# A change to a kernel

A Trainium2 kernel in Tile. Each change is traced through the code before it is run; then its result is given, and at the end why.

## The reference

~~~python
import jax, jax.numpy as jnp
from jax import lax
import numpy as np
D_MODEL = 1024
BATCH = 1
SEQ = 1024
DEPTH = 1
CHUNK = 64
N_META = 16
Q_BLOCK = 128
HEAD_DIM = 64
N_HEADS_FOX = 8
N_HEADS_SB = 8
WIDTH_FOX = N_HEADS_FOX * HEAD_DIM
WIDTH_SB = N_HEADS_SB * HEAD_DIM
D_FF = 2816
CONV_WIDTH = 3
EPS = 1e-6
SPLIT_SIZES = (WIDTH_FOX, WIDTH_FOX, WIDTH_FOX, N_HEADS_FOX,
               WIDTH_SB, WIDTH_SB, WIDTH_SB, D_MODEL, D_MODEL)
PROJ_WIDTH = sum(SPLIT_SIZES)
SPLIT_POINTS = tuple(sum(SPLIT_SIZES[:i + 1]) for i in range(len(SPLIT_SIZES) - 1))
kernel_name = "hybrid_fox_stickbreak_convffn_block"
def rms_norm(x, g):
    xf = x.astype(jnp.float32)
    y = xf * lax.rsqrt(jnp.mean(xf * xf, axis=-1, keepdims=True) + EPS)
    return (y * g.astype(jnp.float32)).astype(x.dtype)
def _split_heads(t, n_heads):
    b, l, _ = t.shape
    return t.reshape(b, l, n_heads, HEAD_DIM).transpose(0, 2, 1, 3)
def _merge_heads(t):
    b, h, l, d = t.shape
    return t.transpose(0, 2, 1, 3).reshape(b, l, h * d)
def forgetting_attention(q, k, v, log_f):
    seq_len = q.shape[2]
    scale = HEAD_DIM ** -0.5
    c = jnp.cumsum(log_f, axis=-1)
    outs = []
    for start in range(0, seq_len, Q_BLOCK):
        end = min(start + Q_BLOCK, seq_len)
        s = jnp.einsum('bhqd,bhkd->bhqk', q[:, :, start:end], k[:, :, :end],
                       preferred_element_type=jnp.float32) * scale
        s = s + c[:, :, start:end, None] - c[:, :, None, :end]
        t_pos = jnp.arange(start, end)[:, None]
        s_pos = jnp.arange(end)[None, :]
        s = jnp.where(s_pos <= t_pos, s, -jnp.inf)
        p = jax.nn.softmax(s, axis=-1)
        outs.append(jnp.einsum('bhqk,bhkd->bhqd', p.astype(v.dtype), v[:, :, :end]))
    return jnp.concatenate(outs, axis=2)
def stick_breaking_attention(q, k, v):
    seq_len = q.shape[2]
    scale = HEAD_DIM ** -0.5
    outs = []
    for start in range(0, seq_len, Q_BLOCK):
        end = min(start + Q_BLOCK, seq_len)
        z = jnp.einsum('bhqd,bhkd->bhqk', q[:, :, start:end], k[:, :, :end],
                       preferred_element_type=jnp.float32) * scale
        t_pos = jnp.arange(start, end)[:, None]
        s_pos = jnp.arange(end)[None, :]
        causal = s_pos < t_pos
        log_keep = jnp.where(causal, jax.nn.log_sigmoid(-z), 0.0)
        later = lax.cumsum(log_keep, axis=3, reverse=True) - log_keep
        a = jnp.where(causal, jnp.exp(jax.nn.log_sigmoid(z) + later), 0.0)
        outs.append(jnp.einsum('bhqk,bhkd->bhqd', a.astype(v.dtype), v[:, :, :end]))
    return jnp.concatenate(outs, axis=2)
def causal_depthwise_conv(u, w, b):
    seq_len = u.shape[1]
    up = jnp.pad(u, ((0, 0), (CONV_WIDTH - 1, 0), (0, 0)))
    out = b.astype(u.dtype)
    for i in range(CONV_WIDTH):
        out = out + w[i] * up[:, i:i + seq_len]
    return out
def setup_inputs(seed: int = 0) -> dict:
    key = jax.random.key(seed)
    ks = jax.random.split(key, 13)
    x = jax.random.normal(ks[0], (BATCH, SEQ, D_MODEL), jnp.float32)
    meta_tokens = jax.random.normal(ks[1], (N_META, D_MODEL), jnp.float32)
    norm_gains = 1.0 + 0.05 * jax.random.normal(ks[2], (DEPTH, 4, D_MODEL), jnp.float32)
    w_in = jax.random.normal(ks[3], (DEPTH, D_MODEL, PROJ_WIDTH), jnp.float32) * D_MODEL ** -0.5
    b_forget = jax.random.uniform(ks[4], (DEPTH, N_HEADS_FOX), jnp.float32, minval=1.0, maxval=6.0)
    w_o_fox = jax.random.normal(ks[5], (DEPTH, WIDTH_FOX, D_MODEL), jnp.float32) * WIDTH_FOX ** -0.5
    w_o_sb = jax.random.normal(ks[6], (DEPTH, WIDTH_SB, D_MODEL), jnp.float32) * WIDTH_SB ** -0.5
    w_out = jax.random.normal(ks[7], (DEPTH, D_MODEL, D_MODEL), jnp.float32) * D_MODEL ** -0.5
    w_up = jax.random.normal(ks[8], (DEPTH, D_MODEL, 2 * D_FF), jnp.float32) * D_MODEL ** -0.5
    conv_w = jax.random.normal(ks[9], (DEPTH, CONV_WIDTH, 2 * D_FF), jnp.float32) * CONV_WIDTH ** -0.5
    conv_b = 0.02 * jax.random.normal(ks[10], (DEPTH, 2 * D_FF), jnp.float32)
    w_down = jax.random.normal(ks[11], (DEPTH, D_FF, D_MODEL), jnp.float32) * D_FF ** -0.5
    return {"x": x, "meta_tokens": meta_tokens, "norm_gains": norm_gains, "w_in": w_in,
            "b_forget": b_forget, "w_o_fox": w_o_fox, "w_o_sb": w_o_sb, "w_out": w_out,
            "w_up": w_up, "conv_w": conv_w, "conv_b": conv_b, "w_down": w_down}
def reference(x, meta_tokens, norm_gains, w_in, b_forget, w_o_fox, w_o_sb, w_out,
              w_up, conv_w, conv_b, w_down):
    batch = x.shape[0]
    meta = jnp.broadcast_to(meta_tokens[None].astype(x.dtype), (batch, N_META, D_MODEL))
    h = jnp.concatenate([meta, x], axis=1)
    for layer in range(DEPTH):
        xn = rms_norm(h, norm_gains[layer, 0])
        proj = xn @ w_in[layer]
        q_a, k_a, v_a, f_a, q_b, k_b, v_b, g_a, g_b = jnp.split(proj, SPLIT_POINTS, axis=-1)
        log_f = jax.nn.log_sigmoid((f_a + b_forget[layer]).astype(jnp.float32))
        o_a = forgetting_attention(_split_heads(q_a, N_HEADS_FOX), _split_heads(k_a, N_HEADS_FOX),
                                   _split_heads(v_a, N_HEADS_FOX), log_f.transpose(0, 2, 1))
        o_b = stick_breaking_attention(_split_heads(q_b, N_HEADS_SB), _split_heads(k_b, N_HEADS_SB),
                                       _split_heads(v_b, N_HEADS_SB))
        y_a = _merge_heads(o_a) @ w_o_fox[layer]
        y_b = _merge_heads(o_b) @ w_o_sb[layer]
        mixed = (jax.nn.sigmoid(g_a) * y_a + jax.nn.sigmoid(g_b) * y_b) @ w_out[layer]
        h = h + rms_norm(mixed, norm_gains[layer, 1])
        xn = rms_norm(h, norm_gains[layer, 2])
        u = causal_depthwise_conv(xn @ w_up[layer], conv_w[layer], conv_b[layer])
        u_gate, u_val = jnp.split(u, 2, axis=-1)
        ffn = (jax.nn.gelu(u_gate, approximate=True) * u_val) @ w_down[layer]
        h = h + rms_norm(ffn, norm_gains[layer, 3])
    return h[:, N_META:]
_drawn_inputs = setup_inputs
def setup_inputs(seed=0):
    import zlib
    import numpy as np
    out = dict(_drawn_inputs(seed))
    spreads = {}
    factors = {'conv_b': 3.51}
    for name, (base, spread) in spreads.items():
        noise = np.random.default_rng([zlib.crc32(name.encode()), seed]).standard_normal(out[name].shape)
        drawn = base * np.exp(spread * noise) if base else spread * noise
        out[name] = __import__('jax').numpy.asarray(drawn.astype(out[name].dtype))
    for name, factor in factors.items():
        out[name] = (out[name] * factor).astype(out[name].dtype)
    return out
~~~

## The kernel

This version passes the check below. Parts that the changes do not touch are left out, as marked.

~~~python
from contextlib import ExitStack
import numpy as np
import concourse.bass as bass
import concourse.tile as tile
from concourse import mybir
from concourse._compat import with_exitstack
F32 = mybir.dt.float32
F32R = mybir.dt.float32r
BF16 = mybir.dt.bfloat16
AF = mybir.ActivationFunctionType
ALU = mybir.AluOpType
AX = mybir.AxisListType
PSUM = bass.MemoryType.PSUM
DRAM = bass.MemoryType.DRAM
P = 128
D = 1024
KT = 8
NM = 16
NX = 1024
L = NM + NX
A0 = 14
NA = L - A0
NH = 8
DH = 64
DFF = 2816
# ... lines 26 to 32 stand in the diff
    w = -(-n // k)
    w += w % 2
# ... lines 35 to 42 stand in the diff
    cp = ctx.enter_context(tc.tile_pool(name="cst", bufs=1))
# ... lines 44 to 55 stand in the diff
    nc.sync.dma_start(cb, conv)
    bfs = cp.tile([NH, 1], F32, name="bfs")
    nc.sync.dma_start(bfs, bfg)
    eps = cp.tile([P, 1], F32, name="eps")
    nc.vector.memset(eps, EPS)
    one1 = cp.tile([P, 1], F32, name="one1")
    nc.vector.memset(one1, 1.0)
    one_sq = cp.tile([P, P], F32, name="one_sq")
    nc.vector.memset(one_sq, 1.0)
    identb = cp.tile([P, P], BF16, name="identb")
    nc.vector.tensor_copy(identb, ident)
    maskb = cp.tile([P, 2, P], BF16, name="maskb")
    nc.vector.tensor_copy(maskb[:, 0, :], cs[:, P : 2 * P])
    nc.vector.tensor_copy(maskb[:, 1, :], cs[:, 2 * P : 3 * P])
    def sub(eng, dst, a, hi):
# ... lines 71 to 81 stand in the diff
    def products(ps, hi, lo, xs, k0, k1, n0, n1):
        xh, xl = xs
        for k in range(k0, k1):
            for s, (w, x) in enumerate(((hi, xh), (hi, xl), (lo, xh))):
                nc.tensor.matmul(
                    ps,
                    w[:, k * P : (k + 1) * P],
                    x[:, k - k0, n0:n1],
                    start=(k == k0 and s == 0),
                    stop=(k == k1 - 1 and s == 2),
                )
    def rstd_row(sqs, w, sb, psp, tag, name):
        n = -(-w // P)
        ps = psp.tile([P, 512], F32, tag=tag, name=f"rp_{name}")
# ... lines 96 to 102 stand in the diff
        nc.vector.reciprocal(rt[:, :n], rt[:, :n])
        dg = sb.tile([P, 4, P], F32, tag="diag", bufs=1, name=f"dg_{name}")
        nc.vector.tensor_tensor(dg[:, :n, :], ident.unsqueeze(1).to_broadcast([P, n, P]),
                                rt[:, :n].unsqueeze(2).to_broadcast([P, n, P]), op=ALU.mult)
        pr = psp.tile([P, 512], F32, tag=tag, name=f"rr_{name}")
        f0 = w // P
        nc.tensor.matmul(pr[:, : f0 * P], one_sq, dg[:, :f0, :].rearrange("p a b -> p (a b)"), start=True, stop=True)
        if f0 < n:
            nc.tensor.matmul(pr[:, f0 * P : w], one_sq, dg[:, f0, f0 * P - at[f0] :], start=True, stop=True)
        return pr[:, :w]
    od = [[dr.tile([P, NA], F32, name=f"od{b}{p}") for p in range(4)] for b in range(2)]
    gd = [dr.tile([P, NA], F32, name=f"gd{i}") for i in range(16)]
    hd = [dr.tile([P, KT, n1 - n0], F32, name=f"hd{i}") for i, (n0, n1) in enumerate(PCA)]
    cd = dr.tile([NH, 2, L], F32, name="cd")
    px = ExitStack()
    xp = px.enter_context(tc.tile_pool(name="xp", reuse_waits="tile", bufs=1, side="right"))
    with ExitStack() as pa:
        xs = []
# ... lines 121 to 174 stand in the diff
        for i in range(2):
            t = ap1.tile([48, 256], F32R, name=f"ptm{i}")
            nc.vector.memset(f(t), 0.0)
            ptm.append(t)
            t = ap1.tile([66, L], F32R, name=f"qb{i}")
            nc.vector.memset(f(t[64:66, :]), 1.0)
            qb.append(t)
            t = ap1.tile([48, 2, 2, DH], F32R, name=f"vm{i}")
            nc.vector.memset(f(t), 0.0)
            vms.append(t)
        smini = [ap1.tile([2, NH, NM], F32, name=f"smini{b}") for b in range(2)]
        vmini = [ap1.tile([P, DH], F32, name=f"vmini{b}") for b in range(2)]
        def v_pair(b, p):
            hi, lo = load_w(wv[b * 4 + p], KT * P, f"v{b}{p}")
            vt = ap1.tile([P, L], F32, tag="vt", name=f"vt{b}{p}")
            for i, (n0, n1) in enumerate(PCS):
                ps = pl.tile([P, 512], F32, tag="lin", name=f"pv{b}{p}{i}")
# ... lines 192 to 194 left out
            for g in range(2):
                pt = psT.tile([P, 4, 2, DH], F32, tag="tr", name=f"vtr{b}{p}{g}")
                for j in range(4):
                    c0 = NM + (4 * g + j) * P
# ... lines 199 to 202 left out
            pt = psT.tile([P, 4, 2, DH], F32, tag="tr", name=f"vtm{b}{p}")
            nc.tensor.transpose(pt[0:NM, 0, :, :].rearrange("p a b -> p (a b)"), vt[:, 0:NM], ident)
            vm = vms[p % 2]
            src = pt[0:NM, 0, :, :]
# ... lines 207 to 212 left out
            for hh in range(2):
                h = 2 * p + hh
                nc.sync.dma_start(vmini[b][NM * h : NM * (h + 1), :], st[:, hh, :])
            return vv, vm
        def qk_head(b, h):
            hi, lo = load_w(wqk[b * NH + h], KT * P, f"qk{b}{h}")
            q2 = ap2.tile([P, L], F32R, tag="q2", name=f"q2{b}{h}")
            k1 = ap2.tile([P, L], F32R, tag="k1", name=f"k1{b}{h}")
            k2 = ap2.tile([66, L], F32R, tag="k2", name=f"k2{b}{h}")
            sc = -0.125 if b == 0 else 0.125
            for i, (n0, n1) in enumerate(PCS):
                ps = pl.tile([P, 512], F32, tag="lin", name=f"pq{b}{h}{i}")
                w = n1 - n0
                products(ps[:, :w], hi, lo, xs[i], 0, KT, 0, w)
                nc.scalar.activation(q2[0:DH, n0:n1], ps[0:DH, :w], AF.Copy, scale=sc)
                nc.vector.scalar_tensor_tensor(q2[DH:P, n0:n1], ps[0:DH, :w], sc, f(q2[0:DH, n0:n1]),
                                               op0=ALU.mult, op1=ALU.subtract)
                nc.scalar.copy(k1[DH:P, n0:n1], ps[DH:P, :w])
# ... lines 231 to 237 stand in the diff
            return q2, k1, q2[0:DH, :], k2[0:DH, :]
        def scores(b, ps, q2, k1, q1, k2, t0, tn, s0, s1, diag):
            n = s1 - s0
            nc.tensor.matmul(ps[:tn, :n], q2[:, t0 : t0 + tn], k1[:, s0:s1], start=True, stop=False)
            nc.tensor.matmul(ps[:tn, :n], q1[:, t0 : t0 + tn], k2[:, s0:s1], start=False, stop=not diag)
            if diag:
                nc.tensor.matmul(ps[:, n - P : n], identb, maskb[:, b, :], start=False, stop=True)
        def weights_of(b, h, qk, i):
# ... lines 246 to 258 stand in the diff
                pss.append(ps)
                scores(b, ps, q2, k1, q1, k2, t0, P, s0, s1, s1 == w)
                if i == 0:
                    scores(b, ps[:, 256:272], q2, k1, q1, k2, A0, 2, 0, NM, False)
                    nc.scalar.copy(smini[b][:, h, :], ps[0:2, 256:272])
                if b == 0:
                    nc.vector.tensor_reduce(mx[:, k : k + 1], ps[:, :n], axis=AX.X, op=ALU.min)
                else:
                    nc.scalar.activation(kp[:, s0:s1], ps[:, :n], AF.Sigmoid, scale=-1.0)
                    nc.scalar.activation(pr[:, s0:s1], ps[:, :n], AF.Sigmoid)
            if b == 0:
                m = mx[:, 0:1]
                if len(pcs) > 1:
                    m = mx[:, 3:4]
                    nc.vector.tensor_reduce(m, mx[:, 0 : len(pcs)], axis=AX.X, op=ALU.min)
                for k, (s0, s1) in enumerate(pcs):
# ... lines 275 to 287 left out
        def attention(b, h, qk, vv, vm):
            p, hh = h // 2, h % 2
            for c in range(4):
                prs = [weights_of(b, h, qk, 2 * c + tb) for tb in range(2)]
                po = psO.tile([P, 256], F32, tag="o", name=f"po{b}{h}{c}")
                tm = psT.tile([P, 512], F32, tag="tr", name=f"tm{b}{h}{c}")
                for tb in range(2):
                    nc.tensor.transpose(tm[0:NM, tb * P : (tb + 1) * P], prs[tb][:, 0:NM], ident)
                pm = ptm[c % 2]
                nc.scalar.copy(pm[0:NM, :], tm[0:NM, 0:256])
                nc.vector.tensor_tensor(pm[32:48, :], tm[0:NM, 0:256], f(pm[0:NM, :]), op=ALU.subtract)
                nc.tensor.matmul(po, vm[:, hh, :, :].rearrange("p a b -> p (a b)"), pm, start=True, stop=False)
                for g in range(c + 1):
                    last = g == c
                    tl = [(2 * g, 0), (2 * g, 1)] + ([] if last else [(2 * g + 1, 0)]) + [(2 * g + 1, 1)]
                    tr = psT.tile([P, 512], F32, tag="tr", name=f"tr{b}{h}{c}{g}")
                    for x, (j, tb) in enumerate(tl):
# ... lines 305 to 311 stand in the diff
                        vj = vv[:, 2 * g + j, hh, :, :].rearrange("p a b -> p (a b)")
                        for s in range(2):
# ... lines 314 to 322 stand in the diff
                    mini(b)
        def mini(b):
            s = smini[b]
            w = ap1.tile([2, NH, NM], F32, name=f"mw{b}")
            nc.vector.tensor_tensor(
                s, s, minim[:, b * NM : (b + 1) * NM].unsqueeze(1).to_broadcast([2, NH, NM]), op=ALU.add)
            if b == 0:
                m = ap1.tile([2, NH], F32, name="mm")
                nc.vector.tensor_reduce(m, s, axis=AX.X, op=ALU.min)
                nc.vector.tensor_tensor(s, s, m.unsqueeze(2).to_broadcast([2, NH, NM]), op=ALU.subtract)
                nc.scalar.activation(w, s, AF.Exp, scale=-1.0)
                nc.vector.tensor_reduce(m, w, axis=AX.X, op=ALU.add)
                nc.vector.reciprocal(m, m)
                nc.vector.tensor_tensor(w, w, m.unsqueeze(2).to_broadcast([2, NH, NM]), op=ALU.mult)
# ... lines 337 to 354 left out
            for h in range(NH):
                nc.sync.dma_start(od[b][h // 2][(h % 2) * DH : (h % 2 + 1) * DH, 0:2], o[:, h, :])
        def gate(x):
            i = x // 2 + 8 * (x % 2)
            hi, lo = load_w(wg[i], KT * P, f"g{i}")
            st = xp.tile([P, NA], F32, tag="gst", bufs=1, name=f"gst{i}")
            for k, (n0, n1) in enumerate(PCS):
                m0 = max(n0, A0)
                w = n1 - m0
                ps = pl.tile([P, 512], F32, tag="lin", name=f"pg{i}{k}")
                products(ps[:, :w], hi, lo, xs[k], 0, KT, m0 - n0, n1 - n0)
                nc.vector.tensor_copy(st[:, m0 - A0 : n1 - A0], ps[:, :w])
            nc.sync.dma_start(gd[i], st)
        heads = [(b, h) for b in range(2) for h in range(NH)]
        def prep(x):
            b, h = heads[x]
            if h % 2 == 0:
# ... lines 372 to 377 stand in the diff
            if x + 1 < len(heads):
                nxt = prep(x + 1)
            if x < len(heads) - LATE:
                gate(x)
    with ExitStack() as pc:
        x2p = pc.enter_context(tc.tile_pool(name="x2p", reuse_waits="tile", bufs=1))
        def x2_tile(i, t, dt, name):
            return x2p.tile([P, KT, PCA[i][1] - PCA[i][0]], dt, tag=f"x{t}{i}", name=f"{name}{i}")
        with ExitStack() as pb:
            with ExitStack() as pb1:
                ga = pb1.enter_context(tc.tile_pool(name="ga", reuse_waits="tile", bufs=2))
                psB = pb1.enter_context(tc.tile_pool(name="psB", reuse_waits="tile", bufs=2, space=PSUM))
                os2 = []
                for i, (n0, n1) in enumerate(PCA):
                    oh, ol = x2_tile(i, "h", F32R, "oh"), x2_tile(i, "l", F32R, "ol")
                    os2.append((oh, ol))
# ... lines 394 to 401 left out
                mp = pb.enter_context(tc.tile_pool(name="mp", reuse_waits="tile", bufs=1, side="right"))
                mh = [mp.tile([P, KT, n1 - n0], F32R, name=f"mh{i}") for i, (n0, n1) in enumerate(PCA)]
                ml = [mp.tile([P, KT, n1 - n0], F32R, name=f"ml{i}") for i, (n0, n1) in enumerate(PCA)]
                for o in range(KT):
                    hi, lo = load_w(wo[o], KT * P, f"o{o}")
                    gs = []
# ... lines 408 to 412 left out
                    for i, (n0, n1) in enumerate(PCA):
                        w = n1 - n0
                        for b in range(2):
                            ps = psB.tile([P, 512], F32, tag=f"y{b}", name=f"y{o}{i}{b}")
                            oh, ol = os2[i]
                            products(ps[:, :w], hi, lo,
                                     (oh[:, 4 * b : 4 * b + 4, :], ol[:, 4 * b : 4 * b + 4, :]),
                                     4 * b, 4 * b + 4, 0, w)
                            nc.vector.tensor_tensor(gs[b][:, n0:n1], ps[:, :w], gs[b][:, n0:n1], op=ALU.mult)
                        m = gs[0][:, n0:n1]
                        nc.vector.tensor_tensor(m, m, gs[1][:, n0:n1], op=ALU.add)
                        nc.scalar.copy(mh[i][:, o, :], m)
                        nc.gpsimd.tensor_tensor(ml[i][:, o, :], m, f(mh[i][:, o, :]), op=ALU.subtract)
            hp = pb.enter_context(tc.tile_pool(name="hp", reuse_waits="tile", bufs=1))
            psN = pb.enter_context(tc.tile_pool(name="psN", reuse_waits="tile", bufs=2, space=PSUM))
            x2 = [None] * len(PCA)
            WMX = max(n1 - n0 for n0, n1 in PCA)
# ... lines 430 to 479 stand in the diff
        acc = [accp.tile([P, NX], F32, name=f"acc{o}") for o in range(KT)]
        NB = NX // 2
        def up_tile(k):
            cv = []
            for s in range(2):
                x = 2 * k + s
                hi, lo = load_w(wup[x], KT * P, f"u{x}")
                u = up.tile([P, NA], F32, tag="u", name=f"u{x}")
                for i, (n0, n1) in enumerate(PCA):
                    ps = pl.tile([P, 512], F32, tag="lin", name=f"pu{x}{i}")
                    products(ps[:, : n1 - n0], hi, lo, x2[i], 0, KT, 0, n1 - n0)
                    nc.scalar.copy(u[:, n0:n1], ps[:, : n1 - n0])
                c = (up if s == 0 else accp).tile([P, NX], F32, tag=f"c{s}", bufs=2 - s, name=f"c{x}")
                nc.vector.tensor_scalar(c, u[:, 2:NA], cb[:, x, 2:3], cb[:, x, 3:4], op0=ALU.mult, op1=ALU.add)
                nc.vector.scalar_tensor_tensor(c, u[:, 1 : NA - 1], cb[:, x, 1:2], c, op0=ALU.mult, op1=ALU.add)
                nc.vector.scalar_tensor_tensor(c, u[:, 0 : NA - 2], cb[:, x, 0:1], c, op0=ALU.mult, op1=ALU.add)
                cv.append(c)
            nc.scalar.activation(cv[0], cv[0], AF.Gelu_apprx_tanh)
            nc.vector.tensor_tensor(cv[1], cv[0], cv[1], op=ALU.mult)
            gh = up.tile([P, NX], F32R, tag="gh", bufs=6, name=f"gh{k}")
            gl = up.tile([P, NX], F32R, tag="gl", bufs=6, name=f"gl{k}")
# ... lines 501 to 518 stand in the diff
                        nc.vector.tensor_tensor(a, ps, a, op=ALU.add)
        pend = None
        k0 = 0
        for gi, n in enumerate(GROUPS):
            gs = []
# ... lines 524 to 550 stand in the diff
                turn(o).tensor_tensor(a, a, hr[:, o, :], op=ALU.add)
                nc.sync.dma_start(out[o, :, c0:c1], a)
def _blocks(w):
    k, n = w.shape
    return np.ascontiguousarray(
        w.reshape(k // P, P, n // P, P).transpose(2, 1, 0, 3)).reshape(n // P, P, k)
def _layout(x, meta_tokens, norm_gains, w_in, b_forget, w_o_fox, w_o_sb, w_out, w_up, conv_w, conv_b, w_down):
    wi = w_in[0]
    cols = np.split(wi, np.cumsum([512, 512, 512, 8, 512, 512, 512, 1024, 1024])[:-1], axis=1)
    qa, ka, va, fa, qb, kb, vb, ga, gb = cols
# ... lines 561 to 567 stand in the diff
    r["bfg"] = b_forget[0].reshape(NH, 1)
    r["wg"] = _blocks(np.concatenate([ga, gb], axis=1))
    r["wo"] = _blocks(np.concatenate([w_o_fox[0], w_o_sb[0]], axis=0))
    r["wout"] = _blocks(w_out[0])
    r["wup"] = _blocks(w_up[0].reshape(D, 2, NK, P).transpose(0, 2, 1, 3).reshape(D, 2 * DFF))
    r["wdn"] = _blocks(w_down[0])
# ... lines 574 to 594 stand in the diff
    laid = _layout(**{k: np.asarray(v) for k, v in inputs.items()})
    nc = _bacc.Bacc("TRN2", target_bir_lowering=False, num_devices=1)
    arrays, args = {}, []
    for name in _INS:
        a = np.ascontiguousarray(laid[name])
        arrays[f"in_{name}"] = a
        args.append(nc.dram_tensor(f"in_{name}", a.shape, mybir.dt.from_np(a.dtype), kind="ExternalInput").ap())
    args.append(nc.dram_tensor("out_0", (KT, P, NX), F32, kind="ExternalOutput").ap())
    with tile.TileContext(nc, schedule_with_timeline_sim=True) as tc:
        block_kernel(tc, *args)
    r = _run(nc, [arrays], core_ids=[0])
    o = r.results[0]["out_0"]
    return np.ascontiguousarray(o.reshape(D, NX).T).reshape(1, NX, D)
~~~

## The check

Each version is built for the chip and then run in the instruction-level simulator with its race detector on. The run must end, and the outputs must be finite and agree with the reference within bounds. A version can fail by a data race, a semaphore race, a deadlock, NaN or inf, wrong values, a read of memory that it has not written, or a refusal by the build. The simulator fills memory that was never written with NaN and refuses most reads of bytes that still belong to an earlier tile. Tile gives a tile its slot at its first write; tiles of one tag take their slots in the order in which the code first writes them, while other ready work may be reordered; a deadlock over slots is found when the kernel is built.

## Change 1, to the kernel above

~~~diff
--- before.py
+++ after.py
@@ -26,7 +26,8 @@
 NK = DFF // P
 EPS = 1e-6
 BIG = 1e30
-GROUPS = [4, 4, 4, 4, 3, 3]
+GROUPS = [4, 4, 4, 4, 6]
+CW = 3 * P + 48
 LATE = 2
 def cuts(n, most):
     k = -(-n // most)
@@ -35,8 +36,9 @@
     return [(a, min(a + w, n)) for a in range(0, n, w)]
 PCS = [(0, 260), (260, 650), (650, L)]
 PCA = [(0, 384), (384, 768), (768, NA)]
+SUB = [(0, 0, 260), (1, 260, 455), (1, 455, 650), (2, 650, 845), (2, 845, L)]
 @with_exitstack
-def block_kernel(ctx, tc, xT, wqk, wv, wf, bfg, wg, wo, wout, wup, wdn, gains, conv, cst, out):
+def block_kernel(ctx, tc, xa, xb, wqk, wv, wf, bfg, wg, wo, wout, wup, wdn, gains, conv, cst, out):
     nc = tc.nc
     def f(ap):
         return ap.bitcast(F32)
@@ -44,12 +46,12 @@
     dr = ctx.enter_context(tc.tile_pool(name="dr", bufs=1, space=DRAM))
     wp = ctx.enter_context(tc.tile_pool(name="w", bufs=2))
     pl = ctx.enter_context(tc.tile_pool(name="pl", bufs=2, space=PSUM))
-    cs = cp.tile([P, 5 * P + 8 + 32 + 16], F32, name="cs")
+    cs = cp.tile([P, CW], F32, name="cs")
     nc.sync.dma_start(cs, cst)
     ident = cs[:, 0:P]
-    ones = cs[:, 3 * P : 4 * P]
-    bmask = cs[:, 5 * P : 5 * P + 8]
-    minim = cs[0:2, 5 * P + 8 : 5 * P + 40]
+    mean1 = cs[:, 3 * P : 3 * P + 1]
+    bmask = cs[:, 3 * P + 8 : 3 * P + 16]
+    minim = cs[0:2, 3 * P + 16 : 3 * P + 48]
     gn = cp.tile([P, 4, KT], F32, name="gn")
     nc.sync.dma_start(gn, gains)
     cb = cp.tile([P, 2 * NK, 4], F32, name="cb")
@@ -71,11 +73,11 @@
         eng.tensor_tensor(dst, a, f(hi), op=ALU.subtract)
     def turn(i):
         return nc.vector if i % 2 else nc.gpsimd
-    def load_w(src, n, what, eng=None):
+    def load_w(src, n, what, eng=None, into=None):
         raw = wp.tile([P, KT * P], F32, tag="wraw", bufs=3, name=f"wr_{what}")
         nc.sync.dma_start(raw[:, :n], src)
-        hi = wp.tile([P, KT * P], F32R, tag="whi", name=f"wh_{what}")
-        lo = wp.tile([P, KT * P], F32R, tag="wlo", name=f"wl_{what}")
+        hi, lo = into or (wp.tile([P, KT * P], F32R, tag="whi", name=f"wh_{what}"),
+                          wp.tile([P, KT * P], F32R, tag="wlo", name=f"wl_{what}"))
         nc.scalar.copy(hi[:, :n], raw[:, :n])
         sub(eng or nc.gpsimd, lo[:, :n], raw[:, :n], hi[:, :n])
         return hi, lo
@@ -96,7 +98,7 @@
         at = [min(P * j, w - P) for j in range(n)]
         for j in range(n):
             for k, sq in enumerate(sqs):
-                nc.tensor.matmul(ps[:, j : j + 1], sq[:, at[j] : at[j] + P], ones[:, 0:1],
+                nc.tensor.matmul(ps[:, j : j + 1], sq[:, at[j] : at[j] + P], mean1,
                                  start=(k == 0), stop=(k == len(sqs) - 1))
         rt = sb.tile([P, 4], F32, tag="rstd", bufs=2, name=f"rt_{name}")
         nc.scalar.activation(rt[:, :n], ps[:, :n], AF.Sqrt, bias=eps)
@@ -121,54 +123,65 @@
         for i, (n0, n1) in enumerate(PCS):
             xs.append((xp.tile([P, KT, n1 - n0], F32R, name=f"xh{i}"),
                        xp.tile([P, KT, n1 - n0], F32R, name=f"xl{i}")))
+        psS = pa.enter_context(tc.tile_pool(name="psS", reuse_waits="tile", bufs=3, space=PSUM))
+        psT = pa.enter_context(tc.tile_pool(name="psT", reuse_waits="tile", bufs=2, space=PSUM))
+        psO = pa.enter_context(tc.tile_pool(name="psO", reuse_waits="tile", bufs=1, space=PSUM))
         with ExitStack() as pn:
-            n1p = pn.enter_context(tc.tile_pool(name="n1p", reuse_waits="tile", bufs=2))
-            npp = pn.enter_context(tc.tile_pool(name="npp", reuse_waits="tile", bufs=2, space=PSUM))
-            wfr = n1p.tile([P, KT, NH], F32, bufs=1, name="wfr")
+            n1p = pn.enter_context(tc.tile_pool(name="n1p", reuse_waits="tile", bufs=4))
+            for i, (pc_, n0, n1) in enumerate(SUB):
+                w = n1 - n0
+                m0 = n0 - PCS[pc_][0]
+                xr = n1p.tile([P, KT, w], F32, tag="xr", name=f"xr{i}")
+                nc.sync.dma_start(xr, xa[:, KT * n0 : KT * n1].rearrange("p (k t) -> p k t", k=KT))
+                sq = n1p.tile([P, KT, w], F32, tag="sq", bufs=1, name=f"sq{i}")
+                nc.scalar.activation(sq, xr, AF.Square)
+                ss = n1p.tile([P, w], F32, tag="ss", bufs=2, name=f"ss{i}")
+                nc.vector.tensor_reduce(ss, sq.rearrange("p k t -> p t k"), axis=AX.X, op=ALU.add)
+                rs = rstd_row([ss], w, n1p, psS, "s", f"a{i}").unsqueeze(1)
+                for k in range(KT):
+                    nc.gpsimd.tensor_scalar(xr[:, k, :], xr[:, k, :], gn[:, 0, k : k + 1], None, op0=ALU.mult)
+                for k in range(0, KT, 4):
+                    xk = xr[:, k : k + 4, :]
+                    hk = xs[pc_][0][:, k : k + 4, m0 : m0 + w]
+                    nc.vector.tensor_tensor(xk, xk, rs.to_broadcast([P, 4, w]), op=ALU.mult)
+                    nc.scalar.copy(hk, xk)
+                    sub(nc.vector, xs[pc_][1][:, k : k + 4, m0 : m0 + w], xk, hk)
+        apl = pa.enter_context(tc.tile_pool(name="apl", reuse_waits="tile", bufs=2))
+        ap1 = pa.enter_context(tc.tile_pool(name="ap1", reuse_waits="tile", bufs=1))
+        ap2 = pa.enter_context(tc.tile_pool(name="ap2", reuse_waits="tile", bufs=2))
+        def forget():
+            wfr = apl.tile([P, KT, NH], F32, tag="pt", bufs=3, name="wfr")
             nc.sync.dma_start(wfr, wf)
-            wfs = n1p.tile([P, KT, 64], F32R, bufs=1, name="wfs")
+            wfs = apl.tile([P, KT, 64], F32R, tag="pt", bufs=3, name="wfs")
             nc.vector.memset(f(wfs), 0.0)
             nc.vector.tensor_copy(wfs[:, :, 0:NH], wfr)
-            nc.vector.tensor_tensor(wfs[:, :, 32 : 32 + NH], wfr, f(wfs[:, :, 0:NH]), op=ALU.subtract)
-            lf = n1p.tile([NH, L], F32, bufs=1, name="lf")
-            fx = n1p.tile([NH, L], F32, bufs=1, name="fx")
+            sub(nc.vector, wfs[:, :, 32 : 32 + NH], wfr, wfs[:, :, 0:NH])
+            fx = apl.tile([NH, L], F32, tag="pr", bufs=4, name="fx")
+            fa = apl.tile([NH, L], F32, tag="pr", bufs=4, name="fa")
+            cc = apl.tile([NH, L], F32, tag="pr", bufs=4, name="cc")
             for i, (n0, n1) in enumerate(PCS):
                 w = n1 - n0
-                xh, xl = xs[i]
-                xr = n1p.tile([P, KT, w], F32, tag="xr", name=f"xr{i}")
-                nc.sync.dma_start(xr, xT[:, :, n0:n1].rearrange("k p t -> p k t"))
-                sq = n1p.tile([P, KT, w], F32, tag="sq", name=f"sq{i}")
-                nc.scalar.activation(sq, xr, AF.Square)
-                rs = rstd_row([sq[:, k, :] for k in range(KT)], w, n1p, npp, "ms", f"a{i}")
+                pf = psS.tile([64, 512], F32, tag="s", name=f"pf{i}")
                 for k in range(KT):
-                    nc.vector.scalar_tensor_tensor(
-                        sq[:, k, :], xr[:, k, :], gn[:, 0, k : k + 1], rs, op0=ALU.mult, op1=ALU.mult)
-                    nc.scalar.copy(xh[:, k, :], sq[:, k, :])
-                    sub(turn(k), xl[:, k, :], sq[:, k, :], xh[:, k, :])
-                pf = npp.tile([64, 512], F32, tag="pf", name=f"pf{i}")
-                for k in range(KT):
-                    for s, x in enumerate((xh, xl)):
+                    for s, x in enumerate(xs[i]):
                         nc.tensor.matmul(pf[:, :w], wfs[:, k, :], x[:, k, :],
                                          start=(k == 0 and s == 0), stop=(k == KT - 1 and s == 1))
-                fl = n1p.tile([NH, w], F32, tag="fl", name=f"fl{i}")
+                fl = fa[:, n0:n1]
                 nc.scalar.copy(fl, pf[32 : 32 + NH, :w])
                 nc.vector.scalar_tensor_tensor(fx[:, n0:n1], pf[0:NH, :w], bfs, fl, op0=ALU.add, op1=ALU.add)
-            fa = n1p.tile([NH, L], F32, bufs=1, name="fa")
             nc.scalar.activation(fa, fx, AF.Abs)
             nc.scalar.activation(fa, fa, AF.Exp, scale=-1.0)
             nc.scalar.activation(fa, fa, AF.Ln, bias=one1[0:NH])
-            nc.vector.scalar_tensor_tensor(lf, fx, 0.0, fa, op0=ALU.min, op1=ALU.subtract)
-            cc = n1p.tile([NH, L], F32, bufs=1, name="cc")
-            nc.vector.tensor_tensor_scan(cc, one1[0:NH].to_broadcast([NH, L]), lf, 0.0, op0=ALU.mult, op1=ALU.add)
-            ch = n1p.tile([NH, 2, L], F32R, bufs=1, name="ch")
-            nc.scalar.copy(ch[:, 0, :], cc)
-            nc.vector.tensor_tensor(ch[:, 1, :], cc, f(ch[:, 0, :]), op=ALU.subtract)
-            nc.sync.dma_start(cd, f(ch))
-        ap1 = pa.enter_context(tc.tile_pool(name="ap1", reuse_waits="tile", bufs=1))
-        ap2 = pa.enter_context(tc.tile_pool(name="ap2", reuse_waits="tile", bufs=2))
-        psS = pa.enter_context(tc.tile_pool(name="psS", reuse_waits="tile", bufs=3, space=PSUM))
-        psT = pa.enter_context(tc.tile_pool(name="psT", reuse_waits="tile", bufs=2, space=PSUM))
-        psO = pa.enter_context(tc.tile_pool(name="psO", reuse_waits="tile", bufs=1, space=PSUM))
+            nc.vector.scalar_tensor_tensor(fa, fx, 0.0, fa, op0=ALU.min, op1=ALU.subtract)
+            nc.vector.tensor_tensor_scan(cc, one1[0:NH].to_broadcast([NH, L]), fa, 0.0, op0=ALU.mult, op1=ALU.add)
+            for s in range(2):
+                ch = apl.tile([NH, L], F32R, tag="kp", name=f"ch{s}")
+                if s == 0:
+                    nc.scalar.copy(ch, cc)
+                    hi = ch
+                else:
+                    sub(nc.vector, ch, cc, hi)
+                nc.sync.dma_start(cd[:, s, :], f(ch))
         ptm = []
         qb = []
         vms = []
@@ -231,7 +244,8 @@
                 nc.vector.tensor_tensor(k2[0:DH, n0:n1], ps[DH:P, :w], f(k1[DH:P, n0:n1]), op=ALU.subtract)
             nc.sync.dma_start(f(k1[0:DH, :]), f(k1[DH:P, :]))
             if b == 0:
-                nc.sync.dma_start(f(k2[64:66, :]), cd[h])
+                if h:
+                    nc.sync.dma_start(f(k2[64:66, :]), cd[h])
                 q1 = qb[h % 2]
                 nc.sync.dma_start(f(q1[0:DH, :]), f(q2[0:DH, :]))
                 return q2, k1, q1[0:66, :], k2[0:66, :]
@@ -246,13 +260,13 @@
             q2, k1, q1, k2 = qk
             w = NM + P * (i + 1)
             t0 = NM + P * i
-            pr = ap2.tile([P, L], F32, tag="pr", bufs=4, name=f"pr{b}{h}{i}")
+            pr = apl.tile([P, L], F32, tag="pr", bufs=4, name=f"pr{b}{h}{i}")
             pcs = cuts(w, 512)
             pss = []
             if b == 1:
-                kp = ap2.tile([P, L], F32, tag="kp", name=f"kp{h}{i}")
+                kp = apl.tile([P, L], F32, tag="kp", name=f"kp{h}{i}")
             else:
-                mx = ap2.tile([P, 8], F32, tag="mx", bufs=4, name=f"mx{h}{i}")
+                mx = apl.tile([P, 8], F32, tag="mx", bufs=4, name=f"mx{h}{i}")
             for k, (s0, s1) in enumerate(pcs):
                 n = s1 - s0
                 ps = psS.tile([P, 512], F32, tag="s", name=f"s{b}{h}{i}{k}")
@@ -305,7 +319,7 @@
                         nc.tensor.transpose(tr[:, x * P : (x + 1) * P],
                                             prs[tb][:, NM + j * P : NM + (j + 1) * P], ident)
                     n = P * len(tl)
-                    pt = ap2.tile([P, 2, 512], F32R, tag="pt", bufs=3, name=f"pt{b}{h}{c}{g}")
+                    pt = apl.tile([P, 2, 512], F32R, tag="pt", bufs=3, name=f"pt{b}{h}{c}{g}")
                     nc.scalar.copy(pt[:, 0, :n], tr[:, :n])
                     nc.vector.tensor_tensor(pt[:, 1, :n], tr[:, :n], f(pt[:, 0, :n]), op=ALU.subtract)
                     for j in range(2):
@@ -314,9 +328,9 @@
                             o0 = P if (last and j == 1) else 0
                             nc.tensor.matmul(po[:, o0:256], vj, pt[:, s, 256 * j : min(256 * j + 256, n)],
                                              start=False, stop=(last and j == 1 and s == 1))
-                ot = ap2.tile([DH, 256], F32, tag="ot", name=f"ot{b}{h}{c}")
+                ot = apl.tile([DH, 256], F32, tag="ot", name=f"ot{b}{h}{c}")
                 nc.scalar.copy(ot, po[DH:P, :])
-                os_ = ap2.tile([DH, 256], F32, tag="os", name=f"os{b}{h}{c}")
+                os_ = apl.tile([DH, 256], F32, tag="os", name=f"os{b}{h}{c}")
                 nc.vector.tensor_tensor(os_, po[0:DH, :], ot, op=ALU.add)
                 nc.sync.dma_start(od[b][p][hh * DH : (hh + 1) * DH, 2 + 256 * c : 258 + 256 * c], os_)
                 if c == 0 and h == NH - 1:
@@ -372,6 +386,8 @@
                 prep.v = v_pair(b, h // 2)
             return qk_head(b, h), prep.v
         nxt = prep(0)
+        forget()
+        nc.sync.dma_start(f(nxt[0][3][64:66, :]), cd[0])
         for x, (b, h) in enumerate(heads):
             qk, (vv, vm) = nxt
             attention(b, h, qk, vv, vm)
@@ -430,50 +446,49 @@
             def row(tag, i):
                 w = PCA[i][1] - PCA[i][0]
                 return hp.tile([P, WMX], F32, tag=tag, bufs=2, name=f"{tag}{i}")[:, :w]
-            for gi, grp in enumerate(([0], [1], [2])):
-                mxs = {i: x2_tile(i, "l", F32, "mixed") for i in grp}
-                sas = {i: row("sa", i) for i in grp}
+            for i, (n0, n1) in enumerate(PCA):
+                w = n1 - n0
+                end = i == len(PCA) - 1
+                mg = x2_tile(i, "l", F32, "mixed")
+                sa = row("sa", i)
+                xr = hp.tile([P, KT, WMX], F32, tag="xr", bufs=1, name=f"xr2{i}")[:, :, :w]
+                nc.sync.dma_start(xr, xb[:, KT * n0 : KT * n1].rearrange("p (k t) -> p k t", k=KT))
                 for o in range(KT):
-                    hi, lo = load_w(wout[o], KT * P, f"wo{gi}{o}", turn(o))
-                    for i in grp:
-                        w = PCA[i][1] - PCA[i][0]
-                        ps = pl.tile([P, 512], F32, tag="lin", name=f"pm{i}{o}")
-                        products(ps[:, :w], hi, lo, (mh[i], ml[i]), 0, KT, 0, w)
-                        nc.scalar.copy(mxs[i][:, o, :], ps[:, :w])
-                        if o == 0:
-                            nc.scalar.activation(sas[i], ps[:, :w], AF.Square)
-                        else:
-                            s2 = row("s2", i)
-                            nc.scalar.activation(s2, ps[:, :w], AF.Square)
-                            nc.vector.tensor_tensor(sas[i], sas[i], s2, op=ALU.add)
-                for i in grp:
-                    n0, n1 = PCA[i]
-                    w = n1 - n0
-                    mx = mxs[i]
-                    rs = rstd_row([sas[i]], w, hp, psN, "ms", f"b{i}")
-                    sa = row("sb", i)
-                    for o in range(KT):
-                        xr = row("xr", i)
-                        nc.sync.dma_start(xr, xT[o, :, A0 + n0 : A0 + n1])
-                        nc.vector.scalar_tensor_tensor(mx[:, o, :], mx[:, o, :], gn[:, 1, o : o + 1], rs,
-                                                       op0=ALU.mult, op1=ALU.mult)
-                        turn(o).tensor_tensor(mx[:, o, :], mx[:, o, :], xr, op=ALU.add)
-                        if o == 0:
-                            nc.scalar.activation(sa, mx[:, o, :], AF.Square)
-                        else:
-                            s2 = row("s3", i)
-                            nc.scalar.activation(s2, mx[:, o, :], AF.Square)
-                            nc.vector.tensor_tensor(sa, sa, s2, op=ALU.add)
-                    nc.sync.dma_start(hd[i], mx)
-                    rs = rstd_row([sa], w, hp, psN, "ms", f"c{i}")
-                    xn = hp.tile([P, KT, WMX], F32, tag="xn", bufs=1, name=f"xn{i}")[:, :, :w]
-                    for o in range(KT):
-                        nc.vector.scalar_tensor_tensor(xn[:, o, :], mx[:, o, :], gn[:, 2, o : o + 1], rs,
-                                                       op0=ALU.mult, op1=ALU.mult)
-                    x2[i] = (x2_tile(i, "h", F32R, "x2h"), x2_tile(i, "l", F32R, "x2l"))
-                    for o in range(KT):
-                        nc.scalar.copy(x2[i][0][:, o, :], xn[:, o, :])
-                        sub(turn(o), x2[i][1][:, o, :], xn[:, o, :], x2[i][0][:, o, :])
+                    hi, lo = load_w(wout[o], KT * P, f"wo{i}{o}", turn(o))
+                    ps = pl.tile([P, 512], F32, tag="lin", name=f"pm{i}{o}")
+                    products(ps[:, :w], hi, lo, (mh[i], ml[i]), 0, KT, 0, w)
+                    nc.scalar.activation(mg[:, o, :], ps[:, :w], AF.Copy, scale=gn[:, 1, o : o + 1])
+                    if o == 0:
+                        nc.scalar.activation(sa, ps[:, :w], AF.Square)
+                    else:
+                        s2 = row("s2", i)
+                        nc.scalar.activation(s2, ps[:, :w], AF.Square)
+                        nc.vector.tensor_tensor(sa, sa, s2, op=ALU.add)
+                rs = rstd_row([sa], w, hp, psN, "ms", f"b{i}").unsqueeze(1)
+                sq = hp.tile([P, KT, WMX], F32, tag="sq", bufs=1, name=f"sq2{i}")[:, :, :w]
+                sqs = []
+                for k in range(0, KT, 4):
+                    mk = mg[:, k : k + 4, :]
+                    nc.vector.tensor_tensor(mk, mk, rs.to_broadcast([P, 4, w]), op=ALU.mult)
+                    (nc.vector if end else nc.gpsimd).tensor_tensor(mk, mk, xr[:, k : k + 4, :], op=ALU.add)
+                    nc.scalar.activation(sq[:, k : k + 4, :], mk, AF.Square)
+                    ss = row(f"ss{k}", i)
+                    nc.vector.tensor_reduce(ss, sq[:, k : k + 4, :].rearrange("p k t -> p t k"), axis=AX.X, op=ALU.add)
+                    sqs.append(ss)
+                nc.sync.dma_start(hd[i], mg)
+                for o in range(KT):
+                    if o % 2:
+                        nc.gpsimd.tensor_scalar(xr[:, o, :], mg[:, o, :], gn[:, 2, o : o + 1], None, op0=ALU.mult)
+                    else:
+                        nc.scalar.activation(xr[:, o, :], mg[:, o, :], AF.Copy, scale=gn[:, 2, o : o + 1])
+                rs = rstd_row(sqs, w, hp, psN, "ms", f"c{i}").unsqueeze(1)
+                x2[i] = (x2_tile(i, "h", F32R, "x2h"), x2_tile(i, "l", F32R, "x2l"))
+                for k in range(0, KT, 4):
+                    xk = xr[:, k : k + 4, :]
+                    hk = x2[i][0][:, k : k + 4, :]
+                    nc.vector.tensor_tensor(xk, xk, rs.to_broadcast([P, 4, w]), op=ALU.mult)
+                    nc.scalar.copy(hk, xk)
+                    sub(nc.vector if end else nc.gpsimd, x2[i][1][:, k : k + 4, :], xk, hk)
         up = pc.enter_context(tc.tile_pool(name="up", reuse_waits="tile", bufs=2, side="right"))
         accp = pc.enter_context(tc.tile_pool(name="accp", reuse_waits="tile", bufs=1))
         psD = pc.enter_context(tc.tile_pool(name="psD", reuse_waits="tile", bufs=3, space=PSUM))
@@ -501,18 +516,20 @@
             nc.scalar.copy(gh, cv[1])
             nc.gpsimd.tensor_tensor(gl, cv[1], f(gh), op=ALU.subtract)
             return gh, gl
-        def down(gi, k0, gs, cols):
+        def down_block(gs, hi, lo, c0, c1, name):
+            ps = psD.tile([P, NB], F32, tag="dn", name=f"pd{name}")[:, : c1 - c0]
+            for k, (gh, gl) in enumerate(gs):
+                for s, (w, x) in enumerate(((hi, gh), (hi, gl), (lo, gh))):
+                    nc.tensor.matmul(ps, w[:, k * P : (k + 1) * P], x[:, c0:c1],
+                                     start=(k == 0 and s == 0), stop=(k == len(gs) - 1 and s == 2))
+            return ps
+        def down(gi, k0, gs):
             n = len(gs)
             for o in range(KT):
-                hi, lo = load_w(wdn[o][:, k0 * P : (k0 + n) * P], n * P, f"d{gi}{o}{cols[0][0]}")
-                for c0, c1 in cols:
-                    ps = psD.tile([P, NB], F32, tag="dn", name=f"pd{gi}{o}{c0}")[:, : c1 - c0]
-                    for k in range(n):
-                        gh, gl = gs[k]
-                        for s, (w, x) in enumerate(((hi, gh), (hi, gl), (lo, gh))):
-                            nc.tensor.matmul(ps, w[:, k * P : (k + 1) * P], x[:, c0:c1],
-                                             start=(k == 0 and s == 0), stop=(k == n - 1 and s == 2))
-                    a = acc[o][:, c0:c1]
+                hi, lo = load_w(wdn[o][:, k0 * P : (k0 + n) * P], n * P, f"d{gi}{o}")
+                for t in range(2):
+                    ps = down_block(gs, hi, lo, t * NB, (t + 1) * NB, f"{gi}{o}{t}")
+                    a = acc[o][:, t * NB : (t + 1) * NB]
                     if gi == 0:
                         nc.scalar.copy(a, ps)
                     else:
@@ -524,27 +541,38 @@
             for k in range(n):
                 gs.append(up_tile(k0 + k))
                 if k == 0 and pend is not None:
-                    down(*pend, [(0, NB), (NB, NX)])
+                    down(*pend)
             pend = (gi, k0, gs)
             k0 += n
-        for t, (c0, c1) in enumerate(((0, NB), (NB, NB + 256), (NB + 256, NX))):
-            w = c1 - c0
-            down(*pend, [(c0, c1)])
-            sa = up.tile([P, NB], F32, tag="c0", bufs=2, name=f"fsa{t}")[:, :w]
-            for o in range(KT):
-                a = acc[o][:, c0:c1]
-                if o == 0:
-                    nc.scalar.activation(sa, a, AF.Square)
-                else:
-                    s2 = up.tile([P, NB], F32, tag="u", name=f"fs{t}{o}")[:, :w]
-                    nc.scalar.activation(s2, a, AF.Square)
-                    nc.vector.tensor_tensor(sa, sa, s2, op=ALU.add)
-            rs = rstd_row([sa], w, up, psD, "dn", f"d{t}")
-            hr = x2p.tile([P, KT, w], F32, tag=f"x{'hlh'[t]}{min(t, 1)}", name=f"hr{t}")
+        gi, k0, gs = pend
+        n = len(gs)
+        wl = []
+        for o in range(KT):
+            if o % 4 == 0:
+                hi4 = x2p.tile([P, 4, n * P], F32R, tag=f"xh{o // 4}", name=f"wlh{o}")
+                lo4 = x2p.tile([P, 4, n * P], F32R, tag=f"xl{o // 4}", name=f"wll{o}")
+            wl.append(load_w(wdn[o][:, k0 * P : (k0 + n) * P], n * P, f"dl{o}", turn(o),
+                             (hi4[:, o % 4, :], lo4[:, o % 4, :])))
+        TW = 256
+        for t in range(NX // TW):
+            c0, c1 = t * TW, (t + 1) * TW
+            hr = x2p.tile([P, KT, TW], F32, tag=f"x{'hl'[t % 2]}2", name=f"hr{t}")
             for i, (n0, n1) in enumerate(PCA):
                 x0, x1 = max(n0, c0 + 2), min(n1, c1 + 2)
                 if x0 < x1:
                     nc.sync.dma_start(hr[:, :, x0 - 2 - c0 : x1 - 2 - c0], hd[i][:, :, x0 - n0 : x1 - n0])
+            sa = up.tile([P, TW], F32, tag="c0", bufs=2, name=f"fsa{t}")
+            for o in range(KT):
+                ps = down_block(gs, *wl[o], c0, c1, f"{gi}{o}{t}")
+                a = acc[o][:, c0:c1]
+                nc.vector.tensor_tensor(a, ps, a, op=ALU.add)
+                if o == 0:
+                    nc.scalar.activation(sa, a, AF.Square)
+                else:
+                    s2 = up.tile([P, TW], F32, tag="u", name=f"fs{t}{o}")
+                    nc.scalar.activation(s2, a, AF.Square)
+                    nc.vector.tensor_tensor(sa, sa, s2, op=ALU.add)
+            rs = rstd_row([sa], TW, up, psD, "dn", f"d{t}")
             for o in range(KT):
                 a = acc[o][:, c0:c1]
                 nc.vector.scalar_tensor_tensor(a, a, gn[:, 3, o : o + 1], rs, op0=ALU.mult, op1=ALU.mult)
@@ -561,7 +589,9 @@
     def qk(q, k):
         return np.concatenate([q.reshape(D, NH, 1, DH), k.reshape(D, NH, 1, DH)], axis=2).reshape(D, 2 * NH * DH)
     r = {}
-    r["xT"] = np.concatenate([meta_tokens, x[0]], axis=0).T.reshape(KT, P, L)
+    xt = np.concatenate([meta_tokens, x[0]], axis=0).T.reshape(KT, P, L).transpose(1, 0, 2)
+    r["xa"] = np.concatenate([xt[:, :, a:b].reshape(P, -1) for _, a, b in SUB], axis=1)
+    r["xb"] = np.concatenate([xt[:, :, A0 + a : A0 + b].reshape(P, -1) for a, b in PCA], axis=1)
     r["wqk"] = _blocks(np.concatenate([qk(qa, ka), qk(qb, kb)], axis=1))
     r["wv"] = _blocks(np.concatenate([va, vb], axis=1))
     r["wf"] = fa.reshape(KT, P, NH).transpose(1, 0, 2)
@@ -574,21 +604,22 @@
     r["gains"] = norm_gains[0].reshape(4, KT, P).transpose(2, 0, 1)
     cvw = np.concatenate([conv_w[0], conv_b], axis=0)
     r["conv"] = cvw.reshape(4, 2, NK, P).transpose(3, 2, 1, 0).reshape(P, 2 * NK, 4)
-    cst = np.zeros((P, 5 * P + 8 + 32 + 16), np.float32)
+    cst = np.zeros((P, CW), np.float32)
     t = np.arange(P)[:, None]
     s = np.arange(P)[None, :]
     cst[:, 0:P] = t == s
     cst[:, P : 2 * P] = np.where(s > t, BIG, 0.0)
     cst[:, 2 * P : 3 * P] = np.where(s >= t, -BIG, 0.0)
-    cst[:, 3 * P : 4 * P] = 1.0 / D
-    cst[:, 5 * P : 5 * P + 8] = (np.arange(P)[:, None] // NM) == np.arange(8)[None, :]
+    c = 3 * P
+    cst[:, c : c + 1] = 1.0 / D
+    cst[:, c + 8 : c + 16] = (t // NM) == np.arange(8)[None, :]
     tm = np.arange(A0, NM)[:, None]
     sm = np.arange(NM)[None, :]
-    cst[0:2, 5 * P + 8 : 5 * P + 8 + NM] = np.where(sm > tm, BIG, 0.0)
-    cst[0:2, 5 * P + 8 + NM : 5 * P + 8 + 2 * NM] = np.where(sm >= tm, -BIG, 0.0)
+    cst[0:2, c + 16 : c + 32] = np.where(sm > tm, BIG, 0.0)
+    cst[0:2, c + 32 : c + 48] = np.where(sm >= tm, -BIG, 0.0)
     r["cst"] = cst
     return r
-_INS = ["xT", "wqk", "wv", "wf", "bfg", "wg", "wo", "wout", "wup", "wdn", "gains", "conv", "cst"]
+_INS = ["xa", "xb", "wqk", "wv", "wf", "bfg", "wg", "wo", "wout", "wup", "wdn", "gains", "conv", "cst"]
 def kernel(**inputs):
     import concourse.bacc as _bacc
     from concourse.bass_utils import run_bass_kernel_spmd as _run
~~~

### Trace

1. Inventory, in diff order.
- `GROUPS` becomes `[4, 4, 4, 4, 6]`. `CW` and `SUB` are new.
- `xT` is replaced by `xa` and `xb`. `cs` narrows to 432 columns with `mean1` in place of `ones`, and `bmask` and `minim` moved.
- `load_w` gains `into`. `rstd_row` uses `mean1`.
- The first norm works over five sub-pieces. psS/psT/psO open earlier, and a new pool `apl` takes tags pt, pr, kp, mx, ot, os.
- The forget gate moves into `forget()`, called after `prep(0)`. The `k2[64:66]` load for head 0 moves behind it.
- The mixed/second norm phase is rewritten with 4-row blocks, and hp gains tags xr and sq.
- The tail keeps the last down weights in x2p tags and runs four 256-column turns. The host layouts follow.

2. Constants. The host writes `cst[:, c : c + 1]`, `c + 8 : c + 16`, `c + 16 : c + 32` and `c + 32 : c + 48` with c = 384. The kernel reads 384, 392:400 and 400:432. `minim[:, b * NM : ...]` therefore picks the `BIG` mask for b=0 and `-BIG` for b=1. CW is 432, so nothing lies outside.

3. Input layout. `xt` is [P, KT, L]. Piece (a, b) holds 8(b-a) values at offset 8a, because `SUB` is contiguous 0, 260, 455, 650, 845, 1040. The read `xa[:, KT * n0 : KT * n1]` splits as (k t), matching the reshape. `xb` starts at A0 + a and its pieces 0, 384, 768 end at 1026, which is NA. `_INS` and the signature both put xa, xb first.

4. `rstd_row` with new widths.
- w=260: n=3, at=[0,128,132], f0=2. The last matmul fills columns 256:260 from `dg[:, 2, 124:]`, four columns.
- w=195: n=2, at=[0,67]. Columns 128:195 come from `dg[:, 1, 61:]`, 67 columns.
- w=256: n=2, f0=2, with no remainder.
- w=384 is the old case, and w=258 gives at=[0,128,130] and two remainder columns from 126.

Each accumulation over k closes before the next column's start flag, so clearing the bank's bits loses no open sum.

5. First norm. `ss` is the sum over k of squares through `rearrange("p k t -> p t k")`, axis X. The matmul with 1/D then gives the mean. Could GpSimd meet PSUM? Its `tensor_scalar` reads only `xr` and `gn`. The one PSUM operand, `rs`, goes to `nc.vector.tensor_tensor(xk, xk, rs...)`, a single PSUM input as the Trainium skill's PSUM page requires. Targets for pieces 1 and 2 are m0=0 and 195 of a 390-wide tile, so all of xs[1] is written. The last two pieces do the same for xs[2].

6. PSUM banks in this phase: pl 2, psS 3, psT 2, psO 1, eight in all. Norm rows use psS tag "s". Each iteration needs two, and the first is read out before `pr` is filled. The tag order is rows, then `pf0..2`, then scores, with no cycle.

7. `forget()`. Tag pt has three slots: wfr and wfs take two, 256 B and 2048 B in a 4096 B slot. Tag pr has four: fx, fa, cc. The first attention tile takes the fourth, and the next waits for fx, whose readers sit earlier in the code. `fa` doubles as fl. `fl` is read into fx for all pieces before `activation(fa, fx, AF.Abs)` overwrites it. The result is min(fx,0) - ln(1+exp(-|fx|)), the log-sigmoid. The scan then reads fa into cc. The kp slots, two of them, hold the high and low ch; `hi` is still live when the second is formed. Both rows reach `cd[:, s, :]`.

8. Is `k2[64:66]` of head 0 read unwritten? `if h:` skips its load only when h is 0 in b=0. `nxt` is `(qk_head, v)`, so `nxt[0][3]` is `k2[0:66, :]`. `nc.sync.dma_start(f(nxt[0][3][64:66, :]), cd[0])` is traced after both cd writes and before `attention(0, 0)`. Tile orders the DRAM write, this read and the score matmul by completion semaphores. The DMA page's warning that queue order is no order is met by those tracked waits. Heads 1 to 7 load cd[h] in later preps.

9. Mixed phase, i=0. `mg[:, o, :]` takes ps scaled by gain 1, while `sa` squares the raw ps, as the reference norm requires. The per-partition scale on an ACTIVATE is a permitted pointer operand. Then mk*rs + xr is h. `ss0` and `ss4` carry both halves into `sqs`. `xr` is overwritten with h*gain 2 after its own add. Tag xl0 holds mg and next x2l: every read of mg precedes x2l's first write in code, so the single slot frees.

10. SBUF in this phase: hp holds xr 12288, sq 12288, four row tags x 2 x 1536 = 12288, diag 2048 and small rstd. With x2p 65664, mp 65664, wp 28672 and constants about 3900 the sum is about 202.9 thousand bytes. The limit is about 208 KiB. Were xp still open it would not fit, but neither would the earlier form. Its close lies in unprinted lines. The up phase, nearly unchanged, sums to about 203 thousand.

11. Groups. 4*4+6 = 22 = NK. Tags gh and gl have six slots. `up_tile(16)` makes five live beside group 3, and `down(*pend)` follows. Tile 17 takes the sixth, and 18 to 21 take the four slots freed. All six then stay live to the tail, with no seventh asked for.

12. Tail weights. `wlh` is [P,4,768], 12288 B, equal to tag xh0's 8*384*4. The same holds for xh1, xl0, xl1. They wait for x2 pieces 0 and 1, last read by `up_tile(21)`, already traced. `into` is a non-empty tuple, so `or` leaves the w-pool tiles uncreated. `hi[:, :n]` is 768 wide, and six k-blocks index exactly that.

13. `hr` uses tags xh2, xl2: 8192 B in 8256 B slots. Turn 0 copies h columns 2:258. Turn 1 copies 258:384 and 384:514. Turn 2 copies 514:768 then 768:770 into 254:256. Turn 3 copies 770:1026. Every column is filled. Turn 2 needs turn 0's slot, released by adds earlier in program order.

14. The tail accumulates `a = ps + a` before squaring, for every o, and acc was set at gi 0. psD's three slots serve blocks and the two row tiles. GpSimd touches only a and hr in SBUF.

15. Weighing. No fault was found. The riskiest new access is head 0's k2 rows, read by the score matmul after the delayed load. The line `nc.sync.dma_start(f(nxt[0][3][64:66, :]), cd[0])`, placed after `forget()` and before the loop, closes it. Residual doubt lies in the builder's view of mixed-shape tags and the larger hp space. The forecast is a pass.

Verdict before the run: it passes the check (chance of passing: 88 in 100).

### Result

The version passed the check.

## Why change 1 passed

A near version produced NaN or inf:

~~~text
NonfiniteError: cd_112 has 2080 nan elements, 100%
~~~

From that version to this one:

~~~diff
--- before.py
+++ after.py
@@ -245,5 +245,6 @@
             nc.sync.dma_start(f(k1[0:DH, :]), f(k1[DH:P, :]))
             if b == 0:
-                nc.sync.dma_start(f(k2[64:66, :]), cd[h])
+                if h:
+                    nc.sync.dma_start(f(k2[64:66, :]), cd[h])
                 q1 = qb[h % 2]
                 nc.sync.dma_start(f(q1[0:DH, :]), f(q2[0:DH, :]))
@@ -387,4 +388,5 @@
         nxt = prep(0)
         forget()
+        nc.sync.dma_start(f(nxt[0][3][64:66, :]), cd[0])
         for x, (b, h) in enumerate(heads):
             qk, (vv, vm) = nxt
~~~

The easiest place to break is the order between the write of `cd` and its first read. The change moves the gate's cumulative sum into `forget()`, which is called after `prep(0)`, while `qk_head(0, 0)` inside `prep(0)` used to load `cd[h]`. In the near version that load is traced before `nc.sync.dma_start(cd[:, s, :], f(ch))`, so no earlier write exists for Tile to make it wait on. It reads DRAM never written, which the simulator fills with NaN. The message fits: `cd` is `[NH, 2, L]`, so one `cd[0]` is 2 x 1040 = 2080 elements, all NaN.

Here `if h:` drops that load for head 0, and `nc.sync.dma_start(f(nxt[0][3][64:66, :]), cd[0])` stands after `forget()` and before the first `attention`. `nxt[0][3]` is `k2[0:66, :]`, so rows 64 and 65 are filled before the first scores. Heads 1 to 7 are prepared inside the loop, after both writes. The kernel before the change wrote `cd` in the first-norm block, ahead of every `prep`. The deciding rule comes from the code and the stated checker behaviour: dependencies follow the traced order, so a read traced ahead of its only writer is not held back. A chip run is not run.

The trace in hindsight. Step 8 decided it: it followed `if h:`, the index `nxt[0][3]` and the place of the delayed load. Step 1 is false in "hp gains tags xr and sq": `row("xr", i)` already used tag xr in hp; the new tags are sq, ss0 and ss4, while sb, s3 and xn go. The other counts recompute, including 12288 B for the tail weights and about 202.9 thousand bytes in the mixed phase. Step 14's "GpSimd touches only a and hr in SBUF" holds for the four turns only: in the tail's weight loads `turn(o)` also gives GpSimd the `lo` subtraction for even o, still in SBUF. Step 10 rested on left-out lines for the close of xp. The pass settles step 15's doubts on mixed-shape tags and hp space as far as build and simulator go.

To carry over. When a producer of a DRAM scratch tile is moved later in a Tile kernel, list every read of that tile, including those inside a prefetch call made before the loop, and check that each is traced after the write.
